# A change to a kernel

A Trainium2 kernel in raw Bass. Each change is traced through the code before it is run; then its result is given, and at the end why.

## The inputs

From the reference program:

~~~python
D_MODEL = 1024
BATCH = 1
SEQ = 512
DEPTH = 1
DEC_BATCH = 8
DEC_SEQ = 1
PAST_LEN = 4096
PAGE_SIZE = 128
GDN_HEADS = 4
GDN_DK = 128
GDN_DV = 128
CONV_W = 4
CHUNK = 64
MLA_HEADS = 4
Q_LORA = 384
KV_LORA = 256
QK_NOPE = 128
QK_ROPE = 64
V_HEAD = 128
ROPE_THETA = 10000.0
Q_BLOCK = 128
MEM_TOKENS = 256
MEM_HEADS = 4
MEM_HD = 128
D_FF = -(-8 * D_MODEL // (3 * 256)) * 256
EPS = 1e-6
GDN_QK = GDN_HEADS * GDN_DK
GDN_V = GDN_HEADS * GDN_DV
CONV_DIM = 2 * GDN_QK + GDN_V
MLA_QDIM = MLA_HEADS * (QK_NOPE + QK_ROPE)
MLA_KVDIM = MLA_HEADS * (QK_NOPE + V_HEAD)
MLA_SCALE = (QK_NOPE + QK_ROPE) ** -0.5
MEM_DIM = MEM_HEADS * MEM_HD
MIX_OUT = GDN_V + MLA_HEADS * V_HEAD
IN_SPLITS = (CONV_DIM, CONV_DIM + GDN_V, CONV_DIM + GDN_V + GDN_HEADS,
             CONV_DIM + GDN_V + 2 * GDN_HEADS, CONV_DIM + GDN_V + 2 * GDN_HEADS + Q_LORA)
IN_DIM = IN_SPLITS[-1] + KV_LORA + QK_ROPE
kernel_name = 'hybrid_gdn_mla_mem_decoder_step'
F32 = jnp.float32
~~~

The reference program's inputs, by name, type and shape:

~~~text
x_prompt: float32 [1, 512, 1024]
x_sample: float32 [8, 1, 1024]
cache_mla_ckv: float32 [1, 320, 128, 256]
cache_mla_kpe: float32 [1, 320, 128, 64]
cache_mem_k: float32 [1, 8, 256, 4, 128]
cache_mem_v: float32 [1, 8, 256, 4, 128]
state_gdn_S: float32 [1, 8, 4, 128, 128]
state_gdn_conv: float32 [1, 8, 3, 1536]
page_table: int32 [8, 32]
mem_prompt: float32 [1, 256, 1024]
norm_mix_g: float32 [1, 1024]
w_in: float32 [1, 1024, 2760]
gdn_conv_w: float32 [1, 4, 1536]
gdn_A_log: float32 [1, 4]
gdn_dt_bias: float32 [1, 4]
gdn_out_norm_g: float32 [1, 128]
mla_q_a_norm_g: float32 [1, 384]
mla_w_q_b: float32 [1, 384, 768]
mla_kv_a_norm_g: float32 [1, 256]
mla_w_kv_b: float32 [1, 256, 1024]
mla_qn_nope_g: float32 [1, 128]
mla_qn_rope_g: float32 [1, 64]
mla_kn_nope_g: float32 [1, 128]
mla_kn_rope_g: float32 [1, 64]
w_mix_out: float32 [1, 1024, 1024]
norm_mem_g: float32 [1, 1024]
mem_wq: float32 [1, 1024, 512]
mem_wk: float32 [1, 1024, 512]
mem_wv: float32 [1, 1024, 512]
mem_wo: float32 [1, 512, 1024]
mem_qn_g: float32 [1, 128]
mem_kn_g: float32 [1, 128]
norm_ffn_g: float32 [1, 1024]
ffn_w_gate: float32 [1, 1024, 2816]
ffn_w_up: float32 [1, 1024, 2816]
ffn_w_down: float32 [1, 2816, 1024]
~~~

## The kernel

This version passes the check below. Parts that the changes do not touch are left out, as marked.

~~~python
import concourse.bass as bass
from concourse import mybir
from contextlib import ExitStack
import numpy as np
F32 = mybir.dt.float32
F32R = mybir.dt.float32r
I32 = mybir.dt.int32
ALU = mybir.AluOpType
ACT = mybir.ActivationFunctionType
AX = mybir.AxisListType.X
RMAX = bass.bass_isa.ReduceOp.max
P = 128
# ... lines 13 to 16 left out
NB = 8
# ... lines 18 to 20 left out
H = 4
# ... lines 22 to 29 left out
RO = 64
HALF = RO // 2
PAGES = 32
# ... lines 33 to 43 left out
C_ID, C_ONE, C_CAUS, C_TRI, C_STR, C_LVL = 0, 128, 256, 384, 448, 512
# ... lines 45 to 62 left out
    for at in (0, CH):
# ... lines 64 to 72 left out
        for at in (0, CH):
# ... lines 74 to 90 left out
    def __init__(self, eng, sem, at=0):
        self.eng, self.sem, self.n = eng, sem, at
# ... lines 93 to 103 left out
def build_in(nc, io, ctx):
    names = {}
    def sem(name):
        if name not in names:
            names[name] = nc.alloc_semaphore(name=name)
        return names[name]
# ... lines 110 to 115 left out
    bank = [ctx.enter_context(nc.psum_tensor(f"bank{i}", [P, 512], F32)) for i in range(8)]
# ... lines 117 to 119 left out
    ident = con[:, C_ID:C_ID + P]
# ... lines 121 to 137 left out
    arena = sb("arena", [P, ARENA])
# ... lines 139 to 142 left out
    def at(off, *dims, p=P):
        n = 1
        for d in dims:
            n *= d
        assert off + n <= ARENA, (off, dims)
        v = arena[0:p, off:off + n]
        if len(dims) == 2:
            v = v.rearrange("p (a b) -> p a b", a=dims[0])
        if len(dims) == 3:
            v = v.rearrange("p (a b c) -> p a b c", a=dims[0], b=dims[1])
        return v
    def bc(ap, *shape):
        return ap.broadcast_to(list(shape))
    def col(ap, p, n, w):
        return bc(ap.unsqueeze(2), p, n, w)
    def row(ap, p, n, w):
        return bc(ap.unsqueeze(1), p, n, w)
# ... lines 160 to 174 left out
    keep = sb("keep", [P, 724])
    qabs = keep[:, 0:64].rearrange("p (b k h) -> p b k h", b=NB, k=2)
    qps = keep[0:RO, 64:96].rearrange("p (b h) -> p b h", b=NB)
# ... lines 178 to 184 stand in the diff
    gbs = keep[0:NB, 480:496].rearrange("p (a h) -> p a h", a=4)
    rsum = keep[:, 496:532].rearrange("p (b h) -> p b h", h=H)
    lat = keep[:, 532:604].rearrange("p (k h b) -> p k h b", k=2, h=H)
# ... lines 188 to 201 left out
    def norm_transpose(tag, xs, gain, dst, ready, extra_sync, high, low):
# ... lines 203 to 207 left out
        s_rs, s_xn, s_tr, s_ev = (sem(f"nt_{x}_{tag}") for x in ("rstd", "scaled", "turned", "evacuated"))
        with nc.Block() as block:
# ... lines 210 to 213 left out
            def _(act):
# ... lines 215 to 222 left out
                for i, (x, rows, loaded) in enumerate(xs):
                    act.wait_ge(s_ev, 2 * i + 2)
                    nc.scalar.activation(high(i, rows), dst[:, :, i * P:i * P + rows], ACT.Copy).then_inc(h_high_ready, 1)
            @block.vector
            def _(dve):
# ... lines 228 to 230 left out
                def evacuate(i):
                    rows = xs[i][1]
                    for half in range(2):
                        dve.wait_ge(s_tr, 2 * i + half + 1)
                        nc.vector.tensor_tensor(dst[:, 4 * half:4 * half + 4, i * P:i * P + rows],
                                                b3(2 * (i % 2) + half, 4, P)[:, :, 0:rows],
                                                col(gain[:, 4 * half:4 * half + 4], P, 4, rows), ALU.mult).then_inc(s_ev, 1)
# ... lines 238 to 277 left out
    with nc.Block() as block:
        @block.vector
        def _(dve):
            nc.vector.memset(eps[:], EPS).then_inc(eps_set, 1)
            nc.vector.memset(small[:], 1.0).then_inc(ssq_set, 1)
            nc.vector.memset(keep[:], 0.0).then_inc(eps_set, 1)
# ... lines 284 to 319 left out
        rows = slice(t * P, t * P + (P if t < NT else NB))
# ... lines 321 to 367 left out
    PREP_W = [(wqb_high, wqb_low, at(A_WQB, 3, 768))] + [(wkv_high[a], wkv_low[a], wkv4[:, :, a, :, :]) for a in range(2)]
# ... lines 369 to 398 left out
    with nc.Block() as block:
# ... lines 400 to 416 left out
        def _(pe):
# ... lines 418 to 458 left out
            def product(n):
# ... lines 460 to 466 left out
                high, low, _ = PREP_W["qkv".index(kind)]
# ... lines 468 to 474 left out
            def turn_queries(h, b, taken):
                if taken:
                    pe.wait_ge(s3_e, taken)
                turn_tiles(b, lambda t: q[:, t * H + h, 0:HD])
                if taken:
                    pe.wait_ge(s3_e, taken + 1)
                turn_tiles(b + 1, lambda t: q[:, t * H + h, HD:HD + RO], RO)
            for i in SLOTS:
                project(i)
                if i == 0:
                    pe.wait_ge(conv_in, 16)
                    nc.tensor.transpose(bank[7][:, 0:TAPS * NCC], cw48, ident[0:TAPS * NCC, 0:TAPS * NCC]).then_inc(conv_turned, 1)
# ... lines 487 to 548 left out
        def _(act):
            st = Steps(act, sem("s3_act"))
            def split_high(i):
                act.wait_ge(ring_in[i % RING], 16 * (i // RING) + 16)
                nc.scalar.activation(ring_high[i % RING][:], ring[i % RING].rearrange("p k n -> p (k n)"), ACT.Copy).then_inc(w_high, 1)
            def evacuate(i):
# ... lines 555 to 563 left out
                nc.scalar.activation(qkvs[:, i, :], bank[b + 1][:, T - HALF_T:HALF_T], ACT.Copy).then_inc(pj_free, 1)
            def first_tap(c):
                act.wait_ge(conv_chain, 1 + 3 * c)
                act.wait_ge(pj_free, c + 1)
                nc.scalar.activation(cvs(c), qkv[:, c, 0:T], ACT.Copy, scale=cw[:, 0, c:c + 1]).then_inc(conv_first, 1)
# ... lines 569 to 583 left out
            def take(n):
# ... lines 585 to 587 left out
                nc.scalar.activation((kk if kind == "k" else vP)[0:rows, t, :], prep_bank(n)[0:rows, :], ACT.Copy).then_inc(s3_mk, 1)
# ... lines 589 to 593 left out
            def weights_high(n):
                high, low, raw = PREP_W[n]
# ... lines 596 to 599 left out
            def rows_high(n, dst, src, gain=1.0):
                act.wait_ge(s3_t, n)
                nc.scalar.activation(dst, src, ACT.Copy, scale=gain).then_inc(s3_h, 1)
            act.wait_ge(tail_w_in, 16)
            for k in range(KD):
                nc.scalar.activation(part3(tail_high)[:, k, :], tailw[:, k, :], ACT.Copy).then_inc(t_high, 1)
            for s in range(RING):
                split_high(s)
            for i in SLOTS:
# ... lines 609 to 622 left out
                if i == 3:
# ... lines 624 to 628 left out
                    nc.scalar.activation(cT_high[:, :, T:TA], b3(6, 2, NB, at=24), ACT.Copy).then_inc(s3_h, 1)
# ... lines 630 to 659 left out
        def _(dve):
# ... lines 661 to 673 left out
            for n, (t, a) in enumerate(TAILS):
                rows = P if t < NT else NB
                dve.wait_ge(tp_done, n + 1)
                if a:
                    nc.vector.tensor_copy(kv[0:rows, t, :], bank[n % 4][0:rows, 0:KL + RO]).then_inc(tp_free, 1)
# ... lines 679 to 714 left out
            def sum_queries(t):
                dve.wait_ge(s3_sq, 3 + t + 1)
                nc.vector.tensor_reduce(sums3[3][:, t * H:(t + 1) * H], sq_q[t % 2][:, :, 0:HD], AX, ALU.add)
                nc.vector.tensor_reduce(sums3[4][:, t * H:(t + 1) * H], sq_q[t % 2][:, :, HD:HD + RO], AX, ALU.add).then_inc(s3_rd, 1)
            def sum_keys(t):
                dve.wait_ge(s3_ks, t + 1)
                nc.vector.tensor_reduce(sums3[5][:, t * H:(t + 1) * H], sq_k[t % 2].rearrange("p (h w) -> p h w", h=H), AX, ALU.add).then_inc(s3_kr, 1)
# ... lines 722 to 727 left out
            def weights_low(n):
                high, low, raw = PREP_W[n]
# ... lines 730 to 739 left out
            def first_norms():
                dve.wait_ge(small_in, SMALL_IN)
                for n in range(3):
                    dve.wait_ge(s3_sq, n + 1)
                    nc.vector.tensor_reduce(sums3[n], sq_first[n], AX, ALU.add).then_inc(s3_ss, 1)
# ... lines 745 to 749 left out
                rope(kv[:, :, KL:KL + RO].unsqueeze(2), 1, angles(C_COS, 1), angles(C_SIN, 1)).then_inc(s3_c, 1)
# ... lines 751 to 846 left out
            nc.vector.tensor_copy(qps, b3(4, H, NB, p=RO, at=64).rearrange("p h b -> p b h")).then_inc(s3_e, 1)
# ... lines 848 to 855 left out
            nc.vector.tensor_reduce(convs, ctap4, AX, ALU.add).then_inc(conv_samples, 1)
# ... lines 857 to 859 left out
    def attention(tag, qT_of, kT_of, v_of, keys_of, scale, dst_of, rope_of=None, causal=False, base=0, beside=None, table=exp_only, outs=(5, 6)):
# ... lines 861 to 867 left out
        with nc.Block() as block:
# ... lines 869 to 913 left out
            def _(act):
                table(act)
                for n in range(n_items + 3):
# ... lines 917 to 926 left out
                    if 0 <= m < n_items:
# ... lines 928 to 931 left out
                        nc.scalar.activation(probT[:, m % 2, 0:nk], bank[3 + m % 2][:, 0:nk], ACT.Copy).then_inc(a_pte, 1)
            @block.vector
            def _(dve):
                st = Steps(dve, sem(f"{tag}_dve"))
                for n in range(n_items + 3):
                    if n < n_items:
# ... lines 938 to 945 left out
                        st(nc.vector.tensor_reduce(nbias[:, n % 3:n % 3 + 1], bank[n % 3][:, 0:nk], AX, ALU.max))
# ... lines 947 to 959 left out
                        beside.step(dve, n, n_items + 2)
    A_CV, A_S4 = 0, 10500
# ... lines 962 to 969 stand in the diff
        for g in groups:
            for n in range(g * GROUP, (g + 1) * GROUP):
# ... lines 972 to 978 stand in the diff
    N2 = NCH * 2
    HALVES = (slice(0, CH), slice(CH, P))
# ... lines 981 to 994 left out
    f_co, f_cot, f_g, f_ga, f_gp, f_gt, f_sq, f_sum, f_ln, f_rs, f_da = (sem(f"feat_{x}") for x in (
        "conv_turned", "conv_taken", "gates", "gate_functions", "gate_sums", "gate_products", "squared", "sums", "logs", "norms", "decay_masked"))
    f_st = sem("feat_scaled")
# ... lines 998 to 1004 stand in the diff
    prob = at(A_L + 1792, PAGES + 1, H)
# ... lines 1006 to 1012 stand in the diff
    W_AT = ((8192, 9216), (A_R + 1024, A_R + 2048))
    w_high = [rounded(f"keys_high{n}", W_AT[n][0], 2 * HK) for n in range(2)]
# ... lines 1015 to 1041 left out
    newton = [keep[:, 653 + n:654 + n] for n in range(3)]
    pick = con[0:NB * H, C_PICK:C_PICK + H * (NB + 1)].rearrange("p (h b) -> p h b", h=H)
    G = (bank[6], bank[7])
    ROWS = (slice(0, CH), slice(CH, P))
    HEADS = [(hh, j, 2 * hh + j) for j in range(2) for hh in range(2)]
# ... lines 1047 to 1053 stand in the diff
            sp.dma_start(at(9216, 2 * P), io["constants"][:, C_BTRI:C_TABLE]).then_inc(table_in, 16)
            sp.dma_start(io["s_conv"][0, :, 0:TAPS - 2, :], io["state_gdn_conv"][0, :, 1:TAPS - 1, :]).then_inc(f_out, 16)
            for w in range(TAPS - 1):
                sp.dma_start(io["p_conv"][0, 0, w, :].rearrange("(c p) -> p c", p=P), qkv[:, :, T + w],
                             allow_slow_non_contiguous=True).then_inc(f_out, 16)
            for b in range(NB):
# ... lines 1060 to 1069 stand in the diff
            for c in range(2 * H, NCC):
                nc.gpsimd.tensor_copy(cv[:, c, :], cvs(c))
            for k in range(2):
# ... lines 1073 to 1076 left out
            for k in range(2):
                nc.gpsimd.tensor_tensor(w_raw[0][:, k, :].rearrange("p (h w) -> p h w", h=H), wrow.rearrange("p (h w) -> p h w", h=H),
                                        col(qz9[:, 0, k, :], P, H, HD), ALU.mult).then_inc(k_mul, 1)
# ... lines 1080 to 1089 left out
        def products(pe, n):
# ... lines 1091 to 1094 left out
            if n == 2:
                pe.wait_ge(h_u, 3)
                nc.tensor.transpose(bank[7][0:NB * H, 0:HD], uw, ident).then_inc(h_turned, 1)
# ... lines 1098 to 1130 left out
        def first_tap(act, n):
# ... lines 1132 to 1143 left out
            if n == 2:
                for k in range(2):
                    nc.scalar.activation(wvv[:, k, :].rearrange("p (h w) -> p h w", h=H), w3[:, k, :, HD:2 * HD], ACT.Copy)
            if n == 5:
                act.wait_ge(k_row, 1)
                nc.scalar.activation(wrow, bank[6][:], ACT.Copy).then_inc(k_taken, 1)
            if n == 11:
                act.wait_ge(k_raw, 2)
                nc.scalar.activation(w_high[0][:], w_raw[0].rearrange("p k w -> p (k w)"), ACT.Copy).then_inc(k_high, 1)
# ... lines 1153 to 1179 left out
                nc.scalar.activation(v, v, ACT.Exp, scale=-0.5).then_inc(f_rs, 1)
        @staticmethod
        def step(dve, n, of):
# ... lines 1183 to 1189 stand in the diff
                nc.vector.memset(gate4, 0.0)
                for hh, rows in enumerate(HALVES):
                    st(nc.vector.tensor_tensor(t1[rows, :, :], ba[rows, :, 1, :], row(dtb[rows, 2 * hh:2 * hh + 2], CH, NCH + 1, 2), ALU.add))
# ... lines 1193 to 1203 left out
            if n == 2:
# ... lines 1205 to 1215 left out
                st(nc.vector.scalar_tensor_tensor(uw, nal, ident[:, 0:1], qgain, ALU.mult, ALU.add))
# ... lines 1217 to 1221 left out
            if n == 5:
                hb = lambda v: v.rearrange("p (h b) -> p b h", h=H)
                nc.vector.tensor_scalar(al9[:, 1:NB + 1, :], hb(nal), -1.0, None, ALU.mult)
                for k in range(2):
                    z = qz9[:, 0:NB, k, :]
                    st(nc.vector.tensor_tensor(z, row(w3[:, k, :, 0], P, NB, H), hb(nal), ALU.mult))
# ... lines 1228 to 1241 left out
            if n == 3:
                dve.wait_ge(f_g, 2)
                nc.vector.tensor_tensor(gtri, col(gate[:, 0:N2], P, N2, CH), row(tri, P, N2, CH), ALU.mult).then_inc(f_g, 1)
# ... lines 1245 to 1253 left out
            if n in (6, 7):
                half = n - 6
                dve.wait_ge(f_gp, 2 + half)
                nc.vector.tensor_tensor(dT[:, 8 * half:8 * half + 8, :], b3(7 - half, 8, CH), col(tmp2[:, 8 * half:8 * half + 8], P, 8, CH), ALU.subtract).then_inc(f_gt, 1)
# ... lines 1258 to 1262 left out
            if n == 10:
                dve.wait_ge(f_ga, 6)
                nc.vector.tensor_tensor(dT, dT, row(tri, P, N2, CH), ALU.mult)
            if n == 11:
                nc.vector.tensor_tensor(dA, dA, row(con[:, C_STR:C_STR + CH], P, N2, CH), ALU.mult).then_inc(f_da, 1)
            if n == 12:
                dve.wait_ge(f_da, 1)
                nc.vector.tensor_tensor(dA, dA, col(beta[:, 0:N2], P, N2, CH), ALU.mult)
# ... lines 1271 to 1282 left out
              rope_of=lambda h: (qpT[h], kpT), causal=True, base=12352, beside=LateFeatures, table=log_exp, outs=(5,))
    recycle()
    loop_ready = sem("loop_ready")
# ... lines 1286 to 1292 stand in the diff
        "lengths", "rstd", "maximum", "maximum_all", "bias", "exp", "values", "quadrants", "latent_sum", "latent"))
    g_cb, g_kv, g_pr, g_am, g_tk, g_as, g_l0, g_m, g_d, g_ks, g_o1, g_r, g_vn, g_vne, g_av, g_ss, g_rs, g_on, g_st, g_ot, g_y = (
        sem(f"gdn_{x}") for x in ("chunk", "tokens_turned", "products", "masked", "tokens_scaled", "levels", "first",
# ... lines 1296 to 1302 left out
    PV_PARTS = -(-(PAGES + 1) // PV_PER)
# ... lines 1304 to 1306 left out
    with nc.Block() as block:
        @block.sync
        def _(sp):
# ... lines 1310 to 1315 left out
            sp.sem_inc(c_in[0][0], 32 * GROUP)
        @block.tensor
        def _(pe):
            def turn_pages(r, n, taken=None):
                nc.tensor.transpose(bank[0][:, 0:P], cpage[r][:, n, 0:P], ident)
# ... lines 1321 to 1327 stand in the diff
                g = i * (2 * PAGES) + (r * PAGES + n)
                loads = i * (32 * GROUP) + 32 * GROUP
                if n == PAGES:
                    loads = i * (32 * GROUP) + (r + 1) * 32 * GROUP
                    r, n = 1 - r, 0
# ... lines 1333 to 1344 stand in the diff
                t = turned[n % 2]
                if n == 0:
# ... lines 1347 to 1352 left out
                last.then_inc(p_k, 1)
            def values(m, q, part):
                lo, hi = part * PV_PER, min((part + 1) * PV_PER, PAGES + 1)
                if part == 0:
                    constant_wait(pe)
                    pe.wait_ge(b_exp, m * H)
                for n in range(lo, hi):
                    g = 32 * (n % 4)
                    src = cpage[q][:, n, :] if n < PAGES else cnew
                    last = nc.tensor.matmul(bank[4 + q][g:g + H, 0:KL], prob[:, n, :], src, start=(n < 4), stop=(n > PAGES - 4))
                if hi == PAGES + 1:
                    last.then_inc(b_pv, 1)
            def latent(m, q):
                constant_wait(pe)
# ... lines 1367 to 1371 left out
            def keys_row(b, q):
                constant_wait(pe)
# ... lines 1374 to 1379 left out
            def gdn(p, c):
                if p == B_TURN:
                    constant_wait(pe)
# ... lines 1383 to 1393 left out
                if p == B_FIRST:
                    constant_wait(pe)
# ... lines 1396 to 1400 left out
                for n in range(LEVELS - 1):
                    if p == B_LEVEL + 2 * n:
                        constant_wait(pe)
# ... lines 1404 to 1409 left out
                    if p == B_LEVEL + 2 * n + 1:
                        constant_wait(pe)
# ... lines 1412 to 1425 left out
                if p == B_VNEW:
                    constant_wait(pe)
# ... lines 1428 to 1432 left out
                if p == B_OUT:
                    constant_wait(pe)
# ... lines 1435 to 1441 left out
                if p == B_TURN_OUT:
                    constant_wait(pe)
# ... lines 1444 to 1449 left out
            pe.wait_ge(c_in[0][0], 32 * GROUP)
            turn_pages(0, 0)
            for i in range(NB // 2):
                for r in range(2):
                    b = 2 * i + r
# ... lines 1455 to 1461 stand in the diff
                                values(b, 1 - r, part)
                        if b and n == SLOT_QD + 1:
# ... lines 1464 to 1472 left out
        def _(act):
            def soften(slot, m, q):
                if slot == SLOT_SOFT:
                    act.wait_ge(p_r, m * PAGES + CREDIT)
                    nc.scalar.activation(score[:, 0:PAGES, :], ssq[q][:], ACT.Ln, scale=1.0 / HD, bias=eps[:]).then_inc(sem("soft_ln"), 1)
                    act.wait_ge(sem("soft_ln"), m)
                    nc.scalar.activation(prob[:, 0:PAGES, :], score[:, 0:PAGES, :], ACT.Exp, scale=-0.5).then_inc(b_rs, 1)
                if slot == SLOT_EXP:
# ... lines 1481 to 1483 left out
                    for h in range(H):
                        nc.scalar.activation(prob[:, :, h], score[:, :, h], ACT.Exp, bias=pmax[:, 8 + h:9 + h], scale=MLA_SCALE,
                                             accum_out=rsum[:, bass.ds(m, 1), h]).then_inc(b_exp, 1)
            def gdn(n, c):
                for k in range(LEVELS - 1):
                    if n == 2 * (B_LEVEL + 2 * k):
                        act.wait_ge(g_m, c * (LEVELS - 1) + (k + 1))
                        for hh in range(2):
                            last = nc.scalar.activation(mlev[ROWS[hh], :, :], G[hh][ROWS[hh], 256:384].rearrange("p (h w) -> p h w", h=2), ACT.Copy)
                        last.then_inc(g_me[k], 1)
                if n == 2 * B_VNEW:
                    act.wait_ge(g_vn, c + 1)
                    for hh in range(2):
                        last = nc.scalar.activation(vnew[ROWS[hh], :, :], G[hh][ROWS[hh], 0:256].rearrange("p (h w) -> p h w", h=2), ACT.Copy)
                    last.then_inc(g_vne, 1)
                if n == 2 * B_OUT + 1:
                    act.wait_ge(g_ss, c + 1)
# ... lines 1501 to 1511 stand in the diff
                act.wait_ge(p_k, g + 1)
                act.wait_ge(p_r, g + 1)
                keys = bank[2 + n % 2]
                nc.scalar.activation(square[n % 2], keys[:], ACT.Square)
                nc.scalar.activation(nope[r][:, n, :], keys[:].rearrange("p (h w) -> p h w", h=H)[:, :, 0], ACT.Copy).then_inc(p_q, 1)
            def next_keys(n, r, b):
                if n == 2 * B_ROW:
                    act.wait_ge(w_row, b + 2)
                    nc.scalar.activation(wrow, bank[5 - r][:], ACT.Copy).then_inc(w_rowt, 1)
                if n == SLOT_HIGH:
                    act.wait_ge(w_rawd, 2 * b + 4)
# ... lines 1523 to 1539 stand in the diff
                            soften(n, b, 1 - r)
            soften(SLOT_SOFT, NB, 1)
            soften(SLOT_EXP, NB, 1)
        @block.gpsimd
        def _(pool):
            def soften(m):
                constant_wait(pool)
                pool.wait_ge(b_mx, m)
                nc.gpsimd.partition_all_reduce(pmax[:, 4:8], pmax[:, 0:4], P, RMAX).then_inc(b_all, 1)
            def lengths(m, q):
                refine = sem("soft_refine")
                r, t = prob[:, 0:PAGES, :], score[:, 0:PAGES, :]
                c = [nk.unsqueeze(2).broadcast_to([P, PAGES, H]) for nk in newton]
                constant_wait(pool)
                pool.wait_ge(p_r, m * PAGES + CREDIT)
                nc.gpsimd.tensor_tensor(nope[q], nope[q], row(al9[:, bass.ds(m, 1), :].rearrange("p b h -> p (b h)"), P, PAGES, H), ALU.mult)
                constant_wait(pool)
# ... lines 1557 to 1559 left out
                constant_wait(pool)
                pool.wait_ge(refine, 5 * m - 4)
                nc.gpsimd.tensor_tensor(ssq[q], ssq[q], c[1], ALU.add).then_inc(refine, 1)
                constant_wait(pool)
                pool.wait_ge(refine, 5 * m - 2)
                nc.gpsimd.tensor_tensor(t, t, ssq[q], ALU.mult).then_inc(refine, 1)
                constant_wait(pool)
                pool.wait_ge(refine, 5 * m - 1)
                nc.gpsimd.tensor_tensor(t, t, c[2], ALU.add).then_inc(refine, 1)
                constant_wait(pool)
                pool.wait_ge(refine, 5 * m)
                nc.gpsimd.tensor_tensor(t, t, r, ALU.mult).then_inc(b_al, 1)
            def out_norm(c):
# ... lines 1573 to 1575 left out
                constant_wait(pool)
# ... lines 1577 to 1579 left out
                constant_wait(pool)
                pool.wait_ge(refine, 6 * c + 1)
                nc.gpsimd.tensor_tensor(s, s, n[1], ALU.add).then_inc(refine, 1)
                constant_wait(pool)
                pool.wait_ge(refine, 6 * c + 3)
                nc.gpsimd.tensor_tensor(t, t, s, ALU.mult).then_inc(refine, 1)
                constant_wait(pool)
                pool.wait_ge(refine, 6 * c + 4)
                nc.gpsimd.tensor_tensor(t, t, n[2], ALU.add).then_inc(refine, 1)
                constant_wait(pool)
                pool.wait_ge(refine, 6 * c + 5)
                nc.gpsimd.tensor_tensor(t, t, r, ALU.mult).then_inc(refine, 1)
                constant_wait(pool)
                pool.wait_ge(refine, 6 * c + 6)
                nc.gpsimd.tensor_tensor(dg, row(eye2, P, 2, CH), col(t, P, 2, CH), ALU.mult).then_inc(g_on, 1)
            def next_keys(b, n):
                nc.gpsimd.tensor_copy(pick4, pick[:, :, bass.ds(b + 1, 1)].rearrange("p h b -> p (h b)")).then_inc(w_mask, 1)
                constant_wait(pool)
                pool.wait_ge(w_rowt, b + 2)
                for k in range(2):
                    nc.gpsimd.tensor_tensor(w_raw[n][:, k, :].rearrange("p (h w) -> p h w", h=H), wrow.rearrange("p (h w) -> p h w", h=H),
                                            col(qz9[:, bass.ds(b + 1, 1), k, :].rearrange("p a h -> p (a h)"), P, H, HD), ALU.mult).then_inc(w_mul, 1)
                for k in range(2):
                    constant_wait(pool)
                    pool.wait_ge(w_mul, 2 * b + (k + 1))
                    nc.gpsimd.tensor_tensor(w_raw[n][:, k, :], w_raw[n][:, k, :], wm[:, k, :], ALU.add).then_inc(w_rawd, 1)
                constant_wait(pool)
                pool.wait_ge(w_highd, b + 3)
                nc.gpsimd.tensor_tensor(w_low[n][:], w_raw[n].rearrange("p k w -> p (k w)"), w_high[n][:].bitcast(F32), ALU.subtract).then_inc(w_ready, 1)
            for i in range(NB // 2):
# ... lines 1610 to 1616 stand in the diff
                        lengths(b, 1 - r)
                        soften(b)
                    next_keys(b, 1 - r)
# ... lines 1620 to 1623 left out
        def _(dve):
            def soften(slot, m, q):
                if slot == SLOT_MAX:
# ... lines 1627 to 1629 left out
                    nc.vector.tensor_tensor(score[:, 0:PAGES, :], nope[q], score[:, 0:PAGES, :], ALU.mult).then_inc(st, 1)
                    dve.wait_ge(st, 2 * m - 1)
                    nc.vector.tensor_tensor(score[:, 0:PAGES, :], pe_, score[:, 0:PAGES, :], ALU.add)
                    nc.vector.tensor_copy(score[:, PAGES, :], snew_of(m)).then_inc(st, 1)
                    dve.wait_ge(st, 2 * m)
                    nc.vector.tensor_reduce(pmax[:, 0:4], score.rearrange("p n h -> p h n"), AX, ALU.max).then_inc(b_mx, 1)
# ... lines 1636 to 1641 left out
                if slot == SLOT_QD + 2:
                    dve.wait_ge(b_la, m)
                    nc.vector.tensor_copy(lat[:, :, :, bass.ds(m, 1)].rearrange("p k h b -> p k (h b)"),
                                          bank[4 + q][:, KL:KL + 2 * H].rearrange("p (k h) -> p k h", k=2)).then_inc(b_lat, 1)
            def snew_of(m):
                return snew9[:, bass.ds(m, 1), :].rearrange("p b h -> p (b h)")
            def per_token(v, c, rows=slice(0, P), w=HD):
                n = rows.stop - rows.start
                return col(v[rows, bass.ds(c * 2, 2)], n, 2, w)
            def two(v, w):
                return v.rearrange("p (j w) -> p j w", w=w)
            def gdn(n, c):
                chain = sem("gdn_dve")
                if n == 2 * B_TURN:
                    dve.wait_ge(g_pr, c + 1)
                    prod = G[1][:, 0:256].rearrange("p (j a w) -> p j a w", j=2, a=2)
                    nc.vector.tensor_tensor(amat, prod[:, :, 1, :], dA[:, bass.ds(c * 2, 2), :], ALU.mult).then_inc(chain, 1)
                    nc.vector.tensor_tensor(attn, prod[:, :, 0, :], dT[:, bass.ds(c * 2, 2), :], ALU.mult)
                    dve.wait_ge(chain, c * 5 + 1)
                    nc.vector.tensor_tensor(alev[:, 0, :, :], amat, row(con[:, C_LVL:C_LVL + CH], P, 2, CH), ALU.mult).then_inc(g_am, 1)
# ... lines 1662 to 1669 left out
                if n == 2 * B_FIRST:
# ... lines 1671 to 1673 left out
                    nc.vector.tensor_tensor(xx[:, 2:4, :], row(eye2, P, 2, CH), alev[:, 0, :, :], ALU.subtract).then_inc(g_x[0], 1)
# ... lines 1675 to 1694 left out
                if n == 2 * B_VNEW:
                    s4 = state.rearrange("p (h w) -> p h w", h=H)
                    nc.vector.tensor_tensor(s4, s4, col(elast[:, bass.ds(c * H, H)], P, H, HD), ALU.mult).then_inc(chain, 1)
                if n == 2 * B_OUT:
# ... lines 1699 to 1706 left out
                    nc.vector.tensor_reduce(osm[:, 0:2], osq, AX, ALU.add).then_inc(g_ss, 1)
# ... lines 1708 to 1713 left out
                if n == 2 * B_TURN_OUT:
                    dve.wait_ge(g_ot, c + 1)
                    for hh in range(2):
                        last = nc.vector.scalar_tensor_tensor(yT[:, 2 * hh:2 * hh + 2, bass.ds(c * CH, CH)], two(G[hh][:, 0:128], CH), g_out,
                                                              zS[:, 2 * hh:2 * hh + 2, bass.ds(c * CH, CH)], ALU.mult, ALU.mult)
                    last.then_inc(g_y, 1)
            def take(g, n):
# ... lines 1721 to 1731 stand in the diff
            for done in (w_rawd, w_highd):
                dve.sem_inc(done, 2)
            nc.vector.memset(bank[4][:], 0.0)
            nc.vector.memset(bank[5][:], 0.0).then_inc(loop_ready, 1)
            take(0, 0)
            take(1, 1)
            for i in range(NB // 2):
                for r in range(2):
# ... lines 1740 to 1745 stand in the diff
                            soften(n, b, 1 - r)
            soften(SLOT_MAX, NB, 1)
            soften(SLOT_MAX + 1, NB, 1)
# ... lines 1749 to 1803 left out
    z6 = {n: sem(f"s6_{n}") for n in ("spread", "spread_done", "kv", "delta", "turned", "blocks", "outer", "updated", "o2", "o_sq",
# ... lines 1805 to 1812 left out
    wx_high, wx_split = ([sem(f"{n}_weights_{x}") for n in ("mix0", "mix1", "memory_q", "memory_k", "memory_v")] for x in ("high", "split"))
# ... lines 1814 to 1829 left out
    class Project:
        def __init__(self, tag, ready, rows_of, w_of, nk, gain, pieces):
            self.ready, self.rows_of, self.w_of, self.nk, self.gain, self.pieces = ready, rows_of, w_of, nk, gain, pieces
            self.done, self.added = sem(f"{tag}_product"), sem(f"{tag}_added")
            self.rs, self.scaled, self.turned, self.taken = (sem(f"{tag}_{x}") for x in ("rstd", "scaled", "turned", "evacuated"))
# ... lines 1835 to 1851 left out
        def turn(self, pe, t):
            rows = P if t < NT else NB
            pe.wait_ge(self.scaled, t + 1)
            for half in range(2):
                if t >= 1:
                    pe.wait_ge(self.taken, 2 * (t - 1) + half + 1)
# ... lines 1858 to 1860 left out
                last.then_inc(self.turned, 1)
# ... lines 1862 to 1876 left out
        def scale(self, dve, t):
            rows = P if t < NT else NB
            dve.wait_ge(self.rs, t + 1)
            if t >= 2:
                dve.wait_ge(self.turned, 2 * (t - 1))
            nc.vector.tensor_scalar(self.xn[0:rows, t % 2, :], x2[0:rows, t, :], self.rstd[0:rows, t:t + 1], None, ALU.mult).then_inc(self.scaled, 1)
        def evacuate(self, dve, t):
            rows = P if t < NT else NB
            for half in range(2):
                dve.wait_ge(self.turned, 2 * t + half + 1)
                nc.vector.tensor_tensor(hT2[:, 4 * half:4 * half + 4, t * P:t * P + rows], b3(6 + half, 4, P)[:, :, 0:rows],
                                        col(self.gain[:, 4 * half:4 * half + 4], P, 4, rows), ALU.mult).then_inc(self.taken, 1)
# ... lines 1889 to 1893 left out
    def weights_high(act, n):
        for c in W_CHUNKS:
            nc.scalar.activation(W_HIGH[n][:, c], W_RAW[n][:, c], ACT.Copy).then_inc(wx_high[n], 1)
# ... lines 1897 to 1901 left out
    with nc.Block() as block:
# ... lines 1903 to 1930 left out
        def _(pe):
# ... lines 1932 to 1948 left out
            def queries(t):
# ... lines 1950 to 1973 left out
            nc.tensor.transpose(bank[3][0:SB, P:2 * P], kq[:, 0, :], ident).then_inc(z6["turned"], 1)
# ... lines 1975 to 2030 left out
        def _(act):
            st = Steps(act, sem("s6_act"))
            def rows_high(t):
                nc.scalar.activation(y_high_of[t], yT[:, :, t * P:t * P + (P if t < NT else NB)], ACT.Copy).then_inc(y_high, 1)
            def memory_rows_high(t):
                act.wait_ge(mix.taken, 2 * t + 2)
                nc.scalar.activation(hm_high_of[t], hT2[:, :, t * P:t * P + (P if t < NT else NB)], ACT.Copy).then_inc(hm_high, 1)
# ... lines 2038 to 2066 left out
            for n in range(4):
                t, half = divmod(n, 2)
                act.wait_ge(m_t, n + 1)
                nc.scalar.activation(memT_high[:, 4 * half:4 * half + 4, t * P:(t + 1) * P], b3(M_BANK[n], 4, P), ACT.Copy).then_inc(m_eh, 1)
# ... lines 2071 to 2087 left out
        def _(dve):
# ... lines 2089 to 2132 left out
            def blocks():
                dve.wait_ge(z6["turned"], 1)
                st(nc.vector.tensor_copy(tok6.rearrange("p a c -> p (a c)"), bank[3][0:SB, 0:2 * P]))
                nc.vector.tensor_tensor(kblk, row(tok6[:, 1, :], SB, SB, HD), col(con[0:SB, C_D32:C_D32 + SB], SB, SB, HD), ALU.mult).then_inc(z6["blocks"], 1)
# ... lines 2137 to 2205 left out
            for h in range(H):
                head = mq4[:, :, h * HD:(h + 1) * HD]
                nc.vector.tensor_tensor(head, head, col(stats[:, 64 + h:64 + NT * H:H], P, NT, HD), ALU.mult).then_inc(q_n, 1)
            for n in range(4):
                dve.wait_ge(m_p, n + 1)
                nc.vector.tensor_copy((mk, mv)[n // 2][:, n % 2, :], bank[M_BANK[n]][:]).then_inc(m_pe, 1)
                if n == 1:
# ... lines 2213 to 2215 left out
                    nc.vector.tensor_reduce(stats[:, 88:96], mk_sq, AX, ALU.add).then_inc(m_ss, 1)
                    dve.wait_ge(m_rs, 1)
                    st(nc.vector.tensor_tensor(k4, k4, col(stats[:, 104:112], P, 8, HD), ALU.mult))
                    nc.vector.tensor_tensor(k4, k4, row(r_mk, P, 8, HD), ALU.mult).then_inc(m_k, 1)
# ... lines 2220 to 2226 left out
    class OutWeights:
# ... lines 2228 to 2245 left out
        def first_tap(act, n):
            if n == 4:
                act.wait_ge(wo_in, 16)
            if 4 <= n < 4 + H:
                k = n - 4
                nc.scalar.activation(wo_high[:, k * DM:(k + 1) * DM], wo[:, k, :], ACT.Copy).then_inc(wo_hi, 1)
# ... lines 2252 to 2291 left out
    with nc.Block() as block:
# ... lines 2293 to 2338 left out
        def _(act):
            log_exp(act)
            for t in range(NT):
                rows = slice(t * P, (t + 1) * P)
                nc.scalar.activation(attn_high[:, :, rows], yT[:, 0:H, rows], ACT.Copy).then_inc(y_high, 1)
            for t in range(NTA):
# ... lines 2345 to 2347 left out
                if t == NT:
                    act.wait_ge(v_y, 1)
                    nc.scalar.activation(attn_high[:, :, T:TA], yT[:, 0:H, T:TA], ACT.Copy).then_inc(y_high, 1)
                    act.wait_ge(fr_in[0], 16)
                    nc.scalar.activation(fr_high[0][:], fring[0].rearrange("p k n -> p (k n)"), ACT.Copy).then_inc(f_wh, 1)
# ... lines 2353 to 2358 left out
        def _(dve):
# ... lines 2360 to 2367 left out
            nc.vector.tensor_tensor(qrow.rearrange("p (h w) -> p h w", h=H), mq_of(NT)[0:NB, :].rearrange("p (h w) -> p h w", h=H),
                                    row(r_mq[0:NB, :], NB, H, HD), ALU.mult).then_inc(v_h, 1)
# ... lines 2370 to 2443 left out
    with nc.Block() as block:
        @block.sync
        def _(sp):
            with sp.Fori(1, NF // 2) as i:
                for s in range(4):
                    sp.wait_ge(f_p, i * 2 + (s // 2 - 1))
                    sp.dma_start(fring[s], (wg, wu)[s % 2][:, :, bass.ds(i * (2 * P) + s // 2 * P, P)]).then_inc(fr_in[s], 16)
# ... lines 2451 to 2467 left out
        def _(act):
            def split_high(i, s):
                act.wait_ge(fr_in[s], i * 16 + 16)
                nc.scalar.activation(fr_high[s][:], fring[s].rearrange("p k n -> p (k n)"), ACT.Copy).then_inc(f_wh, 1)
# ... lines 2472 to 2477 left out
            def inner_high(i, c, lo, early):
                act.wait_ge(f_a, i * 2 + (c + 3))
                nc.scalar.activation(early[:, bass.ds(i * (2 * TA) + (c - 2 * lo) * TA, TA)], act_flat[:, bass.ds(i * (2 * TA) + c * TA, TA)],
                                     ACT.Copy).then_inc(f_ih, 1)
            raw = hT2.rearrange("p k n -> p (k n)")
            for j in range(KD // KROWS):
                nc.scalar.activation(h2_high[:, j * HROWS:(j + 1) * HROWS], raw[:, j * HROWS:(j + 1) * HROWS], ACT.Copy).then_inc(f_hh, 1)
# ... lines 2485 to 2499 left out
            for n in range(3):
                act.wait_ge(d_in[n], 16)
                nc.scalar.activation(down_high[n][:], down_raw[n].rearrange("p k n -> p (k n)"), ACT.Copy).then_inc(e_wh, 1)
# ... lines 2503 to 2561 left out
    with nc.Block() as block:
# ... lines 2563 to 2591 left out
        def _(pe):
# ... lines 2593 to 2606 left out
            def turn(i, c):
# ... lines 2608 to 2611 left out
                nc.tensor.transpose(bank[6 + c][0:NB, 0:P], yf[c][:, T:TA], ident).then_inc(e_t, 1)
# ... lines 2613 to 2623 left out
        def _(act):
            def split_high(i, n):
                act.wait_ge(d_in[n], i * 16 + 16)
                nc.scalar.activation(down_high[n][:], down_raw[n].rearrange("p k n -> p (k n)"), ACT.Copy).then_inc(e_wh, 1)
# ... lines 2628 to 2634 left out
            for k, m in zip(STARTS, GROUPS):
                nc.scalar.activation(act_high[2][:, (k - EARLY) * TA:(k - EARLY + m) * TA], act_flat[:, k * TA:(k + m) * TA], ACT.Copy).then_inc(e_ah, 1)
# ... lines 2637 to 2685 left out
    arrays, io = {}, {}
# ... lines 2687 to 2689 left out
        io[name] = nc.dram_tensor(f"in_{name}", a.shape, _mybir.dt.from_np(a.dtype), kind="ExternalInput").ap()
    for name, shape in OUTS.items():
        io[name] = nc.dram_tensor(f"out_{name}", shape, F32, kind="ExternalOutput").ap()
# ... lines 2693 to 2695 left out
~~~

## The check

Each version is built for the chip and then run in the instruction-level simulator with its race detector on. The run must end, and the outputs must be finite and agree with the reference within bounds. A version can fail by a data race, a semaphore race, a deadlock, NaN or inf, wrong values, a read of memory that it has not written, or a refusal by the build. The simulator fills memory that was never written with NaN and refuses most reads of bytes that still belong to an earlier tile. The race detector takes semaphore waits and drains, with what follows from them, as order. Queue order serves between TensorE's matmuls and transposes, except in the row-tile case below; on another engine it does not order a compute instruction's write after an earlier compute instruction's read, whatever the distance. It also counts as data races, when nothing orders them, two engines on one PSUM bank and 32-partition quadrant, reads included; two matmuls from different row tiles of one tiling mode into one bank and quadrant; and two Pool instructions in which different Q7 cores both read or both write the same 16 partitions, the cores being counted from each operand's start partition. A wait on an engine's compute instruction covers its earlier compute instructions. Most reads of SBUF or PSUM bytes last written under another tensor's name are refused, padding included.

## Change 1, to the kernel above

~~~diff
--- before.py
+++ after.py
@@ -178,7 +178,7 @@
     snew9 = keep[:, 608:644].rearrange("p (b h) -> p b h", h=H)
     snew = snew9[:, 1:NB + 1, :]
     osm = keep[:, 644:653]
-    qpair = keep[:, 660:724].rearrange("p (b a h) -> p b a h", b=NB, a=2)
+    qparts = keep[:, 660:724].rearrange("p (b a h) -> p b a h", b=NB, a=2)
     qgain = keep[:, 96:128]
     cnew = keep[:, 128:384]
     convs = keep[:, 384:480].rearrange("p (c b) -> p c b", b=NB)
@@ -962,8 +962,9 @@
     cv = at(A_CV, NCC, T)
     A_C = 10500
     cpage = [at(A_C + (1 - r) * 8192, PAGES, KL) for r in range(2)]
-    kpage = [at(A_C + 16384 + r * 2048, PAGES, RO) for r in range(2)]
     GROUP = 4
+    BLOCK = P // GROUP
+    kpage = [at(A_C + 16384 + r * 2048, PAGES // GROUP, GROUP * RO) for r in range(2)]
     c_in = [[nc.alloc_semaphore(name=f"pages_in_{r}_{g}") for g in range(PAGES // GROUP)] for r in range(2)]
     GROUPS_C = range(PAGES // GROUP)
     def load_pages(sp, i, r, groups=GROUPS_C):
@@ -972,7 +973,8 @@
                 phys = sp.value_load(table[0:1, bass.ds(i * (2 * PAGES) + (r * PAGES + n), 1)], min_val=0,
                                      max_val=io["cache_mla_ckv"].shape[1] - 1)
                 sp.dma_start(cpage[r][:, n, :], io["cache_mla_ckv"][0, bass.ds(phys, 1), :, :].rearrange("a p c -> (a p) c")).then_inc(c_in[r][g], 16)
-                sp.dma_start(kpage[r][:, n, :], io["cache_mla_kpe"][0, bass.ds(phys, 1), :, :].rearrange("a p c -> (a p) c")).then_inc(c_in[r][g], 16)
+                sp.dma_start(kpage[r][(n - g * GROUP) * BLOCK:(n - g * GROUP + 1) * BLOCK, g, :].rearrange("p (q c) -> p q c", q=GROUP),
+                             io["cache_mla_kpe"][0, bass.ds(phys, 1), :, :].rearrange("a (q p) c -> p (a q) c", q=GROUP)).then_inc(c_in[r][g], 16)
     A_DT = 6144
     A_DA = 7168
     A_GS = 10240
@@ -998,7 +1000,7 @@
     f_ss, f_gst, f_at = sem("feat_sample_squares"), sem("feat_dve"), sem("feat_act")
     AT_PRODUCTS, AT_SUMS = (5, 6), 7
     A_L = A_C + 20480
-    kturn = [at(A_L + n * 128, 128) for n in range(2)]
+    kturn = at(A_L, 2, P)
     square = [at(A_L + 256 + n * 512, 512) for n in range(2)]
     nope = [at(A_L + 1280 + n * 128, PAGES, H) for n in range(2)]
     quads = at(A_L + 1536, KL)
@@ -1006,7 +1008,7 @@
     score = at(A_L + 1924, PAGES + 1, H)
     ssq = [at(A_L + 2056 + n * 128, PAGES, H) for n in range(2)]
     pmax = at(A_L + 2312, 12)
-    qpcur = [at(A_L + 2324 + n * 8, 2 * H) for n in range(2)]
+    qpcur = [at(43176 + n * 2 * GROUP * H, 2, GROUP * H) for n in range(2)]
     A_R = A_L + 2340
     turned = [rounded(f"turned{n}", A_R + n * 512, 512) for n in range(2)]
     HK = H * HD
@@ -1047,7 +1049,7 @@
     usq, uss, u0, us, ut, nal, uw = (at(17600 + 32 * n, NB * H) for n in range(7))
     h_u, h_len, h_ln, h_root, h_turned, h_copied = (sem(f"reflection_{x}") for x in ("vectors", "lengths", "log", "root", "turned", "weights_copied"))
     k_mask, k_row, k_taken, k_mul, k_raw, k_high = (sem(f"first_keys_{x}") for x in ("row_masked", "row", "row_taken", "scaled", "turned", "high"))
-    p_w, pair_in = sem("pairs_cleared"), sem("pair_in")
+    parts_in = sem("rope_queries_in")
     class LateFeatures:
         @staticmethod
         def loads(sp):
@@ -1060,10 +1062,10 @@
                 sp.dma_start(io["s_conv"][0, b, TAPS - 2, :].rearrange("(c p) -> p c", p=P), qkvs[:, :, b],
                              allow_slow_non_contiguous=True).then_inc(f_out, 16)
             load_pages(sp, 0, 0, GROUPS_C[:1])
-            sp.wait_ge(p_w, 1)
-            sp.dma_start(qpair[0:RO, :, 0, :], qps).then_inc(pair_in, 16)
-            sp.dma_start(qpair[RO:P, :, 1, :], qps).then_inc(pair_in, 16)
-            sp.wait_ge(pair_in, 32)
+            for m in range(GROUP):
+                for k in range(2):
+                    sp.dma_start(qparts[m * BLOCK:(m + 1) * BLOCK, :, k, :], qps[k * BLOCK:(k + 1) * BLOCK, :, :]).then_inc(parts_in, 16)
+            sp.wait_ge(parts_in, 16 * 2 * GROUP)
             sp.wait_ge(f_out, 16 * (TAPS + NB))
         @staticmethod
         def pool(pool):
@@ -1183,7 +1185,6 @@
             st = late_chain[0]
             if n == 0:
                 st = late_chain[0] = Steps(dve, f_gst)
-                nc.vector.memset(qpair, 0.0).then_inc(p_w, 1)
                 nc.vector.tensor_tensor(usq, qgain, qgain, ALU.mult).then_inc(h_u, 1)
                 nc.vector.memset(al9[:], 0.0)
                 nc.vector.memset(qz9[:], 0.0)
@@ -1286,7 +1287,8 @@
     def constant_wait(eng):
         eng.wait_ge(loop_ready, 1)
     p_t, p_h, p_e, p_kt, p_k, p_q, p_r, p_cur = (sem(f"page_{x}") for x in (
-        "turned", "high", "taken", "rope_keys_taken", "keys", "squared", "summed", "queries"))
+        "turned", "high", "taken", "rope_keys_turned", "keys", "squared", "summed", "queries"))
+    p_kr = sem("page_rope_keys_read")
     w_mask, w_row, w_rowt, w_mul, w_rawd, w_highd, w_ready = (sem(f"keys_{x}") for x in (
         "row_masked", "row", "row_taken", "scaled", "turned", "high", "ready"))
     b_al, b_rs, b_mx, b_all, b_nb, b_exp, b_pv, b_qd, b_la, b_lat = (sem(f"soft_{x}") for x in (
@@ -1321,7 +1323,6 @@
                 nc.tensor.transpose(bank[0][:, P:2 * P], cpage[r][:, n, P:2 * P], ident).then_inc(p_t, 1)
                 if taken is not None:
                     pe.wait_ge(p_e, taken)
-                nc.tensor.transpose(bank[1][:, 2 * P:3 * P], kpage[r][:, n:n + 2, :].rearrange("p n w -> p (n w)"), ident)
                 nc.tensor.transpose(bank[1][:, 0:P], cpage[r][:, n + 1, 0:P], ident)
                 nc.tensor.transpose(bank[1][:, P:2 * P], cpage[r][:, n + 1, P:2 * P], ident).then_inc(p_t, 1)
             def turn_next(i, r, n):
@@ -1333,12 +1334,15 @@
                 if n % GROUP == 0:
                     pe.wait_ge(c_in[r][n // GROUP], loads)
                 turn_pages(r, n, g)
-            def rope_scores(i, r, n):
-                pe.wait_ge(p_kt, i * PAGES + (r * (PAGES // 2) + n // 2 + 1))
-                if n == 0:
-                    pe.wait_ge(p_cur, 2 * i + (r + 1))
-                    pe.wait_ge(w_rowt, 2 * i + (r + 1))
-                nc.tensor.matmul(bank[4 + r][:, n * H:(n + 2) * H], kturn[n // 2 % 2], qpcur[r], start=True, stop=True)
+            def rope_scores(b, r, g):
+                pe.wait_ge(p_kt, b * (PAGES // GROUP) + g + 1)
+                if g == 0:
+                    pe.wait_ge(p_cur, b + 1)
+                    pe.wait_ge(w_rowt, b + 1)
+                out = bank[4 + r][:, g * GROUP * H:(g + 1) * GROUP * H]
+                for k in range(2):
+                    last = nc.tensor.matmul(out, kturn[:, k, :], qpcur[r][:, k, :], start=(k == 0), stop=(k == 1))
+                last.then_inc(p_kr, 1)
             def page_products(i, r, n):
                 g = i * (2 * PAGES) + (r * PAGES + n)
                 pe.wait_ge(p_e, g + 1)
@@ -1455,7 +1459,8 @@
                     for p in range(PAGES // 2):
                         n = 2 * p
                         page_products(i, r, n)
-                        rope_scores(i, r, n)
+                        if n % GROUP == 2:
+                            rope_scores(b, r, n // GROUP)
                         turn_next(i, r, n + 2)
                         for part in (n - SLOT_PV, n - SLOT_PV + 1):
                             if b and 0 <= part < PV_PARTS:
@@ -1501,11 +1506,10 @@
                     nc.scalar.activation(osm[:, 2:4], osm[:, 0:2], ACT.Ln, scale=1.0 / HD, bias=eps[:]).then_inc(sem("gdn_ln"), 1)
                     act.wait_ge(sem("gdn_ln"), c + 1)
                     nc.scalar.activation(osm[:, 4:6], osm[:, 2:4], ACT.Exp, scale=-0.5).then_inc(g_rs, 1)
-            def take_rope(g, p):
-                act.wait_ge(p_t, g + 2)
-                nc.scalar.activation(kturn[p % 2], bank[1][:, 2 * P:3 * P], ACT.Copy).then_inc(p_kt, 1)
             def take_high(g, n):
                 act.wait_ge(p_t, g + 1)
+                if g >= 2:
+                    act.wait_ge(p_k, g - 1)
                 nc.scalar.activation(turned[n % 2][:, 0:KL], bank[n % 2][:, 0:KL], ACT.Copy).then_inc(p_h, 1)
             def squares(i, r, n):
                 g = i * (2 * PAGES) + (r * PAGES + n)
@@ -1523,17 +1527,14 @@
                     nc.scalar.activation(w_high[1 - r][:], w_raw[1 - r].rearrange("p k w -> p (k w)"), ACT.Copy).then_inc(w_highd, 1)
             act.sem_inc(p_q, CREDIT)
             take_high(0, 0)
-            take_rope(0, 0)
             take_high(1, 1)
             for i in range(NB // 2):
                 for r in range(2):
                     b = 2 * i + r
                     for n in range(PAGES):
                         g = i * (2 * PAGES) + (r * PAGES + n)
+                        take_high(g + 2, n)
                         squares(i, r, n)
-                        take_high(g + 2, n)
-                        if n % 2 == 0:
-                            take_rope(g + 2, n // 2 + 1)
                         gdn(n, b)
                         next_keys(n, r, b)
                         if b:
@@ -1610,7 +1611,10 @@
                 for r in range(2):
                     b = 2 * i + r
                     pool.wait_ge(g_ks, b + 1)
-                    nc.gpsimd.tensor_copy(qpcur[r], qpair[:, bass.ds(b, 1), :, :].rearrange("p a b h -> p (a b h)")).then_inc(p_cur, 1)
+                    for m in range(GROUP):
+                        rows = slice(m * BLOCK, (m + 1) * BLOCK)
+                        last = nc.gpsimd.tensor_copy(qpcur[r][rows, :, m * H:(m + 1) * H], qparts[rows, b, :, :])
+                    last.then_inc(p_cur, 1)
                     nc.gpsimd.tensor_copy(cb, cv[:, :, bass.ds(b * CH, CH)]).then_inc(g_cb, 1)
                     out_norm(b)
                     if b:
@@ -1721,11 +1725,20 @@
                 dve.wait_ge(p_h, g + 1)
                 t = turned[n % 2]
                 nc.vector.tensor_tensor(t[:, KL:2 * KL], bank[n % 2][:, 0:KL], t[:, 0:KL].bitcast(F32), ALU.subtract).then_inc(p_e, 1)
+            def turn_rope(b, r, n):
+                if n % GROUP == 0:
+                    g = n // GROUP
+                    dve.wait_ge(c_in[r][g], (b // 2 + 1) * 32 * GROUP)
+                    if b or g:
+                        dve.wait_ge(p_kr, b * (PAGES // GROUP) + g)
+                    nc.vector.transpose(kturn.rearrange("p k w -> p (k w)"), kpage[r][:, g, :].rearrange("p (q k w) -> p k q w", q=GROUP, k=2)).then_inc(p_kt, 1)
             def sum_squares(i, r, n):
                 g = i * (2 * PAGES) + (r * PAGES + n)
                 dve.wait_ge(p_q, g + (1 + CREDIT))
                 nc.vector.tensor_reduce(ssq[r][:, n, :], square[n % 2].rearrange("p (h w) -> p h w", h=H), AX, ALU.add).then_inc(p_r, 1)
             nc.vector.memset(state[:], 0.0)
+            for q in qpcur:
+                nc.vector.memset(q, 0.0)
             dve.sem_inc(p_r, CREDIT)
             for done in (g_st, g_rs, g_y, w_rowt, w_mask, w_row, w_ready):
                 dve.sem_inc(done, 1)
@@ -1740,6 +1753,7 @@
                     b = 2 * i + r
                     for n in range(PAGES):
                         take(i * (2 * PAGES) + (r * PAGES + n + 2), n)
+                        turn_rope(b, r, n)
                         sum_squares(i, r, n)
                         gdn(n, b)
                         if b:
~~~

### Trace

1. Diff in order.
- `qpair` becomes `qparts`, same keep[660:724].
- `kpage` becomes [128, 8, 256]; BLOCK = 32; the rope-key DMA puts page n in partitions 32(n%4) on, group g.
- `kturn` becomes one [128, 2, 128] buffer at A_L, without a second slot.
- `qpcur` moves to 43176, two of [128, 2, 16].
- `p_w`/`pair_in` go; `parts_in` counts 8 DMAs; the `qpair` memset goes.
- `p_kt` is renamed inside and moves to DVE; `p_kr` is new.
- The PE rope transpose into bank 1 goes; `rope_scores` becomes two matmuls per four pages.
- ACT loses `take_rope`; `take_high` gains a wait on `p_k` and moves ahead of `squares`.
- Pool writes `qpcur` in four partition blocks.
- DVE gains `turn_rope` and memsets of `qpcur`.

2. Key layout. Page n = 4g+m lands at partition 32m+p, column 64q+c, token 32q+p. Source and destination are both [32, 4, 64]. The transpose reads "p k q w" and writes 256 columns, so by 32×32 blocks kturn[32m+w, k, 32q+p] is dim 32k+w of token 32q+p. The Trainium skill's VectorE page says the DVE transposes 32×32 blocks independently, which is exactly what this uses. Sizes 128 and 256 divide by 32. It does not say which dtypes are taken; nothing printed refuses F32.

3. Query layout. `qparts[32m.., :, k, :]` takes qps[32k..32k+32], [32, 8, 4] on both sides. Eight DMAs give 128 = 16*2*4, the awaited count; m = 3, k = 1 fills partitions 96 to 127, so every byte of `qparts` is written and the lost memset leaves no hole. `qps` was written in an earlier Block. The block-diagonal `qpcur` makes column 4m+h the score of page 4g+m. Output columns 16g..16g+15 are n*H+h, first group 0..15, last 112..127. Contraction is 32 dims for k = 0 plus 32 for k = 1, start on the first. Values agree.

4. `kturn` reuse. Group 0 of batch 0 waits for nothing on `p_kr`; group 1 waits 1, group 7 of batch 7 waits 63; PE adds one per group after both matmuls. PE waits b*8+g+1 on `p_kt`. Each transpose is held until the previous products end, so one slot is enough.

5. Does that close a cycle? DVE at n = 4 waits for `p_kr` 1, from PE at n = 2. PE there needs `p_e` of page 2, taken by DVE at n = 0, `p_kt` 1 from n = 0, and `p_cur` 1. The old code demanded `p_cur` 1 already at n = 0, before page 2 was turned, so the demand is looser. No cycle appears.

6. `kpage` reload. `turn_rope` waits (b//2+1)*128, the count PE uses for the same group. The transposes are followed by `p_kt`, PE and later `b_pv`; SP's wait lines are left out. PE's earlier reads of `kpage` were covered through PE completion, and the DVE reads reach PE by `p_kt`.

7. `take_high(g+2)` before `squares(g)`: at page 2 it waits `p_k` 1, page 0's products, which replaces the order that `squares` gave for `turned`. At the last trip, page 257 waits `p_k` 256. The former ACT read of bank 1 columns 256:384 is gone along with its writer.

8. `qpcur` zeros and first write. DVE: `nc.vector.memset(q, 0.0)` with no increment, over all 128 partitions and 32 columns. Pool at b = 0: `pool.wait_ge(g_ks, 1)` and then `tensor_copy(qpcur[r][rows, :, m*H:(m+1)*H], ...)`. Does `g_ks` = 1 imply the memset? The chunk copy that increments `g_cb` stands after the same wait, and `p_cur`, formerly needed by PE at n = 0, also came after it. So the first unit of `g_ks` cannot come from chunk 0's own work; it must be a priming unit, and its line is left out. DVE's printed priming list is `(g_st, g_rs, g_y, w_rowt, w_mask, w_row, w_ready)` plus `p_r`, `w_rawd`, `w_highd`: `g_ks` is not there. The completion signal that would cover the memset is `loop_ready`, and Pool's loop starts with no `constant_wait(pool)`; the ones printed lie in helpers reached later. Even a bare `sem_inc` from DVE would not do: the Trainium skill's PSUM page says sequencer instructions wait only for dispatch, not for completion. Hence for b = 0 the DVE memset of `qpcur[0]` and Pool's four copies write the same bytes with nothing printed to order them. The old copy wrote the whole `qpcur` and had no memset to meet.

9. For b = 1, `g_ks` 2 requires chunk 0's work, which passes through DVE work after the memsets, so `qpcur[1]` is ordered.

10. Pool neighbours. Copy m = 1 starts at partition 32, so by the check's counting core 0 reads and writes 32..47 and core 1 has 48..63. The next instruction, `nc.gpsimd.tensor_copy(cb, cv[...])`, covers 128 partitions, so core 2 reads and writes 32..47. No wait stands between. The Trainium skill's GPSIMD page says consecutive Pool instructions are no barrier between the Q7 cores. The check counts different cores both reading or both writing the same 16 partitions as a race, reads included. This pair meets it for m = 1, 2, 3 in every batch, whatever primes `g_ks`. Copy m = 0 uses cores 0 and 1 on their own partitions and is clean.

11. Space. `qpcur` ends at 43240; ARENA and other tenants there are left out, so the total cannot be formed. `kpage` keeps its 2048 columns per r.

12. Weighing. Values, counts and `kturn` reuse close. Two unordered pairs found above stay: the partition-offset Pool copies next to the full-width `cb` copy, certain from the printed lines, and the memset against the first copies, which rests on a priming line out of print. Both are data races, and both are met in the first batch. The forecast is a data race report.

Verdict before the run: it fails with a data race (chance of passing: 12 in 100).

### Result

The version failed with a data race.

~~~text
RaceCondition: Single-core race (core 0)
WRITE(arena) without proper synchronization with prior op WRITE(arena) which is DVE instruction #404, but this WRITE is only synchronized with DVE instructions through #402.
Prior Instruction I-13044 : DVE Memset out=[dt.float32@arena_set+43176:[[43296, 128], [1, 32]]] mode=Const constant=0 
Current Instruction I-12535 :  PL TensorCopy wait:S[gdn_state_products]>=1 out=[dt.float32@arena_set+43176:[[43296, 32], [16, 2], [1, 4]]] in=[dt.float32@keep_set+660:[[724, 32], [1, 8]]] 
~~~

## Trying a fix

Step 8 found this: DVE #404 is the `qpcur[0]` memset at 43176, I-12535 Pool's first copy behind `gdn_state_products` 1. Step 10's core hazard needs mending too, including against the preceding `w_low` write. Pool needs waits on `loop_ready`, `w_ready` and `p_cur`.

~~~diff
--- before.py
+++ after.py
@@ -1611,9 +1611,14 @@
                 for r in range(2):
                     b = 2 * i + r
+                    constant_wait(pool)
                     pool.wait_ge(g_ks, b + 1)
+                    if b:
+                        pool.wait_ge(w_ready, b + 1)
                     for m in range(GROUP):
                         rows = slice(m * BLOCK, (m + 1) * BLOCK)
                         last = nc.gpsimd.tensor_copy(qpcur[r][rows, :, m * H:(m + 1) * H], qparts[rows, b, :, :])
                     last.then_inc(p_cur, 1)
+                    constant_wait(pool)
+                    pool.wait_ge(p_cur, b + 1)
                     nc.gpsimd.tensor_copy(cb, cv[:, :, bass.ds(b * CH, CH)]).then_inc(g_cb, 1)
                     out_norm(b)
~~~

`loop_ready` is incremented after both memsets, before DVE waits in the printed loop. `w_ready` starts at 1 and gains one per `next_keys`, so b + 1 names the preceding batch's write; `p_cur` b + 1 names the last block copy. Pool has already issued what each self-wait counts, so no cycle appears. The remaining risks are left-out increments of `w_ready`, and a fault hidden so far in the `kpage` reload or the wide `transpose`. Chance of passing: 70 in 100.

The patched version passed the check.

The run confirms that the patched version passes; it was not run on a chip. The patch cures the fault named: Pool now starts its copies after both memsets. No run tested the `w_ready` and `p_cur` waits alone, so step 10's pair is not proven. The second `constant_wait(pool)` adds no order. Given up is any overlap of the block copies with the `w_low` write before and the `cb` copy after. Another place to clear `qpcur` might be an earlier Block, if no other tenant uses those bytes from there on; the left-out lines do not show that, and it was not run.

## Why change 1 failed

The rule comes from the check: order between engines comes from semaphore waits and drains, with what follows from them. A unit of `g_ks` that stands before chunk 0's work orders the DVE memset before Pool's copy only if that unit is itself ordered after the memset's completion. Before the change Pool's copy wrote all of `qpcur[r]` and no memset met it.

A chip is exposed too. Its engines run in parallel and are ordered only through semaphores, and a memset landing after the copy would wipe the queries. Harm on a chip is not run.

The trace in hindsight. Step 8 decided it and holds. It rested on a left-out priming line; `wait:S[gdn_state_products]>=1`, synchronised only through #402, settles that the wait does not cover the memset.

Step 10's pair, the copies for m = 1, 2, 3 against the `cb` copy, was ranked first in step 12. The message does not name it, and the m = 0 copy precedes it on Pool. It follows from the check's rule, but no run shows it: the patched version orders it by the `p_cur` wait in the same patch. Of step 11's open total only ARENA closes: the message shows an arena row of 43296, above 43240; the other tenants there stay left out.

To carry over. When a change adds an initialising write on one engine and a partial write of the same buffer on another, trace whether the second engine's first-trip wait is met by a primed count, and whether that count covers the initialiser.
